# A change to a kernel

A Trainium2 kernel in Tile. Each change is traced through the code before it is run; then its result is given, and at the end why.

## The inputs

From the reference program:

~~~python
D_MODEL = 1024
BATCH = 1
SEQ = 2048
DEPTH = 1
GRID_W = 64
ATTN_HEADS = 8
HEAD_DIM = 64
ATTN_WIDTH = ATTN_HEADS * HEAD_DIM
WIN_ROWS = 8
WIN_COLS = 16
Q_COLS = 16
BAND_COLS = 2 * WIN_COLS
CONV_WIDTH = D_MODEL - ATTN_WIDTH
CONV_K = 31
IN_WIDTH = 3 * ATTN_WIDTH + 2 * CONV_WIDTH
N_EXPERTS = 16
EC_CAPACITY_FACTOR = 2
EXPERT_FF = 2048
NORM_EPS = 1e-6
kernel_name = "hybrid_natten_conformer_ec_moe_encoder"
_drawn_inputs = setup_inputs
def setup_inputs(seed: int = 0) -> dict:
    key = jax.random.key(seed)
    ks = jax.random.split(key, 20)
    f32 = jnp.float32
    nrm = lambda k, shape, scale: jax.random.normal(k, shape, f32) * scale
    gain = lambda k, shape: 1.0 + 0.02 * jax.random.normal(k, shape, f32)
    return {
        "x": jax.random.normal(ks[0], (BATCH, SEQ, D_MODEL), f32),
        "norm1_g": gain(ks[1], (DEPTH, D_MODEL)),
        "w_in": nrm(ks[2], (DEPTH, D_MODEL, IN_WIDTH), D_MODEL ** -0.5),
        "rpb": nrm(ks[3], (DEPTH, ATTN_HEADS, 2 * WIN_ROWS - 1, 2 * WIN_COLS - 1), 0.02),
        "conv_w": nrm(ks[4], (DEPTH, CONV_K, CONV_WIDTH), CONV_K ** -0.5),
        "conv_b": nrm(ks[5], (DEPTH, CONV_WIDTH), 0.02),
        "conv_ln_g": gain(ks[6], (DEPTH, CONV_WIDTH)),
        "conv_ln_b": nrm(ks[7], (DEPTH, CONV_WIDTH), 0.02),
        "attn_out_g": gain(ks[8], (DEPTH, ATTN_WIDTH)),
        "conv_out_g": gain(ks[9], (DEPTH, CONV_WIDTH)),
        "w_out": nrm(ks[10], (DEPTH, D_MODEL, D_MODEL), (2 * DEPTH * D_MODEL) ** -0.5),
        "norm2_g": gain(ks[11], (DEPTH, D_MODEL)),
        "w_router": nrm(ks[12], (DEPTH, D_MODEL, N_EXPERTS), D_MODEL ** -0.5),
        "w_gate": nrm(ks[13], (DEPTH, N_EXPERTS, D_MODEL, EXPERT_FF), D_MODEL ** -0.5),
        "w_up": nrm(ks[14], (DEPTH, N_EXPERTS, D_MODEL, EXPERT_FF), D_MODEL ** -0.5),
        "w_down": nrm(ks[15], (DEPTH, N_EXPERTS, EXPERT_FF, D_MODEL), (2 * DEPTH * EXPERT_FF) ** -0.5),
        "final_g": gain(ks[16], (D_MODEL,)),
    }
def setup_inputs(seed=0):
    import zlib
    import numpy as np
    out = dict(_drawn_inputs(seed))
    spreads = {}
    factors = {'norm1_g': 2.822,
     'rpb': 5.79,
     'conv_b': 3.305,
     'conv_ln_g': 4.918,
     'conv_ln_b': 5.644,
     'attn_out_g': 5.829,
     'conv_out_g': 5.747,
     'norm2_g': 5.831,
     'final_g': 2.859}
    for name, (base, spread) in spreads.items():
        noise = np.random.default_rng([zlib.crc32(name.encode()), seed]).standard_normal(out[name].shape)
        drawn = base * np.exp(spread * noise) if base else spread * noise
        out[name] = __import__('jax').numpy.asarray(drawn.astype(out[name].dtype))
    for name, factor in factors.items():
        out[name] = (out[name] * factor).astype(out[name].dtype)
    return out
~~~

## The kernel

This version passes the check below. Parts that the changes do not touch are left out, as marked.

~~~python
from contextlib import ExitStack
import concourse.bass as bass
import concourse.tile as tile
from concourse import mybir
from concourse.masks import make_identity
from concourse._compat import with_exitstack
F32 = mybir.dt.float32
F32R = mybir.dt.float32r
BF16 = mybir.dt.bfloat16
I32 = mybir.dt.int32
AF = mybir.ActivationFunctionType
ALU = mybir.AluOpType
AX = mybir.AxisListType
P = 128
T = 2048
D = 1024
H = 8
E = 16
FF = 2048
CAP = 256
EPS = 1e-6
NEG = -1.0e30
# ... lines 23 to 36 stand in the diff
PV_N = 144
C_ONES, C_TRI, C_IOTA, C_BASE, C_AUX = 0, 128, 256, 512, 528
C_N = 528 + 32
@with_exitstack
def kernel_body(
    ctx: ExitStack,
    tc: tile.TileContext,
    x: bass.AP,
    xT: bass.AP,
    w_in: bass.AP,
    tb: bass.AP,
    pv: bass.AP,
    rows: bass.AP,
# ... lines 50 to 56 left out
):
    nc = tc.nc
    ctx.enter_context(tc.manual_schedule())
    const = ctx.enter_context(tc.tile_pool(name="const", bufs=1))
    dram = ctx.enter_context(tc.tile_pool(name="dram", bufs=1, space=bass.MemoryType.DRAM))
# ... lines 62 to 64 left out
    big = ctx.enter_context(tc.tile_pool(name="big", bufs=N_SLOTS))
# ... lines 66 to 69 left out
    def slot(shape, dt=F32):
        return big.tile(shape, dt, tag="s", name=uid("s"))
    def e2(shape, dt=F32):
        return sm.tile(shape, dt, tag="e2", name=uid("e"))
    def col(n=1, dt=F32, tag="c"):
        return tiny.tile([P, n], dt, tag=f"{tag}{n}", name=uid("c"))
    def bank(shape, dt=F32):
        return psum.tile(shape, dt, tag="b", name=uid("b"))
    pe = [None]
    def mm(o, l, r, start, stop):
        pe[0] = nc.tensor.matmul(o, l, r, start=start, stop=stop)
    def tr(o, i, idt):
        pe[0] = nc.tensor.transpose(o, i, idt)
    def load(dst, src):
        i = nc.sync.dma_start(dst, src)
        tc.add_manual_dep(
            i.ins, pe[0].ins.name, mybir.DependencyInfo(mybir.DependencyClass.Sync, mybir.DependencyReason.DATA),
            reason="load order",
        )
    def mm3(o, lh, ll, rh, rl, start, stop):
        mm(o, lh, rh, start, False)
        mm(o, lh, rl, False, False)
        mm(o, ll, rh, False, stop)
    def split(hi, lo, src):
        nc.scalar.activation(hi, src, AF.Copy)
        nc.vector.tensor_tensor(lo, src, hi.bitcast(F32), op=ALU.subtract)
    ident = const.tile([P, P], F32, name="ident")
    make_identity(nc, ident)
    pv_sb = const.tile([P, PV_N], F32, tag="pv", name="pv_sb")
# ... lines 99 to 117 stand in the diff
    h2_scr = dram.tile([T, D], F32, name="h2_scr")
    hT = []
    def load_xT(c):
        ts_ = []
        for dh in range(2):
            t = slot([P, 4, 512])
            nc.sync.dma_start(
                t, xT[dh * 512 : (dh + 1) * 512, c * 512 : (c + 1) * 512].rearrange("(a p) t -> p a t", p=P)
            )
            ts_.append(t)
        return ts_
    def load_x(c):
        ts_ = []
        for hf in range(2):
            t = slot([P, 2, D])
            r0 = c * 512 + hf * 256
            nc.sync.dma_start(t, x[r0 : r0 + 256, :].rearrange("(a p) d -> p a d", p=P))
            ts_.append(t)
        return ts_
    def norm_scale(xs):
        ms = col(4, tag="ms")
        for j in range(4):
            t = xs[j // 2][:, j % 2, :]
            nc.scalar.activation(t, t, AF.Square, accum_out=ms[:, j : j + 1])
        return rsqrt_mean(ms, D, 4)
    def spread(r):
        rb = bank([P, 512])
        for j in range(4):
            tr(rb[:, j * P : (j + 1) * P], r[:, j : j + 1].to_broadcast([P, P]), ident)
        return rb
    def norm_apply(c, xt, rb):
        parts = [(slot([P, 4, 512], F32R), slot([P, 4, 512], F32R)) for _ in xt]
        def rest(k):
            dh, bs = k // 2, slice(2 * (k % 2), 2 * (k % 2) + 2)
            hi, lo = parts[dh]
            eng = nc.gpsimd if k == POOL_LO and c else nc.vector
            eng.tensor_tensor(out=lo[:, bs], in0=xt[dh][:, bs], in1=hi[:, bs].bitcast(F32), op=ALU.subtract)
        for k in range(4):
            dh, b = divmod(k, 2)
            v = xt[dh]
            for a in range(2 * b, 2 * b + 2):
                g = pv_sb[:, PV_G1 + dh * 4 + a : PV_G1 + dh * 4 + a + 1]
                nc.vector.scalar_tensor_tensor(v[:, a, :], v[:, a, :], g, rb, op0=ALU.mult, op1=ALU.mult)
            bs = slice(2 * b, 2 * b + 2)
            nc.scalar.activation(parts[dh][0][:, bs], v[:, bs], AF.Copy)
            if k:
                rest(k - 1)
        rest(3)
        hT.append(parts)
    def load_w(*cols):
        raw = const.tile([P, 8, 256], F32, tag="ab", name=uid("raw"))
        n = 256 // len(cols)
        for s, f0 in enumerate(cols):
# ... lines 171 to 174 left out
    def split_w(raw, s, eng=None):
        w = slot([P, 2, 8, P], F32R)
        v = raw[:, :, s * P : (s + 1) * P]
        nc.scalar.activation(w[:, 0], v, AF.Copy)
        (eng or nc.gpsimd).tensor_tensor(out=w[:, 1], in0=v, in1=w[:, 0].bitcast(F32), op=ALU.subtract)
        return w
    def proj(ps, w, c, permute=False):
        for d in range(8):
# ... lines 183 to 186 left out
            mm3(ps, w[:, 0, d, :], w[:, 1, d, :], rh, rl, d == 0, d == 7)
    fill, later = [], []
    now, credit = [0], [0.0]
    def pump(t):
        now[0] += t
        credit[0] += t
        while fill and credit[0] >= fill[0][0]:
            cost, f = fill.pop(0)
# ... lines 195 to 198 left out
        while later and later[0][0] <= now[0]:
            later.pop(0)[1]()
    def conv_block(i, u):
        a = slot([P, T])
        tap_w = lambda k: pv_sb[:, PV_CW + i * 31 + k : PV_CW + i * 31 + k + 1]
        def first():
            nc.vector.tensor_scalar(
                a, u, tap_w(15), pv_sb[:, PV_CB + i : PV_CB + i + 1], op0=ALU.mult, op1=ALU.add
            )
        def tap(k):
            sh = k - 15
            s, e = max(0, -sh), T - max(0, sh)
            nc.vector.scalar_tensor_tensor(
                a[:, s:e], u[:, s + sh : e + sh], tap_w(k), a[:, s:e], op0=ALU.mult, op1=ALU.add
            )
        def to_tokens(b):
            ps = bank([P, 4, P])
            for j in range(4):
                tr(ps[:, j, :], a[:, (b * 4 + j) * P : (b * 4 + j + 1) * P], ident)
            st = e2([P, 4, P])
            nc.scalar.activation(st, ps, AF.Copy)
            nc.scalar.dma_start(dw_scr[b, :, :, i * P : (i + 1) * P], st)
# ... lines 221 to 223 left out
        return [(1.3, first)] + [(2.3, lambda k=k: tap(k)) for k in range(31) if k != 15] + [(0, finish)]
    def a_or_g(w, c):
        ps = bank([P, 512])
        proj(ps, w, c)
        return ps
    def gate_a(i, u, wa, wg, c, between=None):
        pg = a_or_g(wg, c)
        sg = e2([P, 512])
# ... lines 232 to 235 left out
        nc.vector.tensor_tensor(u[:, c * 512 : (c + 1) * 512], pa, sg, op=ALU.mult)
    def q_part(b, w, c):
        ps = bank([P, 512])
        proj(ps, w, c, permute=True)
        hi, lo = e2([P, 512], F32R), e2([P, 512], F32R)
        nc.scalar.activation(hi, ps, AF.Copy, scale=0.125)
        nc.vector.scalar_tensor_tensor(lo, ps, 0.125, hi.bitcast(F32), op0=ALU.mult, op1=ALU.subtract)
        cs = slice(c * 512, (c + 1) * 512)
        nc.sync.dma_start(qh_scr[b * P : (b + 1) * P, cs].bitcast(F32), hi.bitcast(F32))
        nc.sync.dma_start(ql_scr[b * P : (b + 1) * P, cs].bitcast(F32), lo.bitcast(F32))
    def k_part(b, w, c):
        ps = bank([P, 512])
        proj(ps, w, c)
        hi, lo = e2([P, 512], F32R), e2([P, 512], F32R)
        split(hi, lo, ps)
        cs = slice(c * 512, (c + 1) * 512)
        nc.sync.dma_start(kh_scr[b * P : (b + 1) * P, cs].bitcast(F32), hi.bitcast(F32))
        nc.sync.dma_start(kl_scr[b * P : (b + 1) * P, cs].bitcast(F32), lo.bitcast(F32))
    def v_part(hh, wh, wl, t):
        c, j = divmod(t, 4)
        ps = bank([P, 256])
        for d in range(8):
# ... lines 258 to 271 stand in the diff
        for scr, o in ((qh_scr, (h % 2) * 64), (ql_scr, (1 - h % 2) * 64)):
# ... lines 273 to 279 stand in the diff
            load(kl.bitcast(F32), kl_scr[h * 64 : (h + 2) * 64, :].bitcast(F32))
# ... lines 281 to 296 stand in the diff
        kind, i = jobs[n]
        if kind == "a":
            raws[n] = load_w(2048 + i * P, 1536 + i * P)
        elif kind == "v":
            raws[n] = load_w(1024 + i * 256)
        elif i % 2 == 0:
            raws[n] = raws[n + 1] = load_w(512 * (kind == "k") + i * P)
    def prepare(n):
        kind, i = jobs[n]
        raw = raws.pop(n)
        if kind == "v":
            wh, wl = slot([P, 8, 256], F32R), slot([P, 8, 256], F32R)
            nc.scalar.activation(wh, raw, AF.Copy)
            nc.gpsimd.tensor_tensor(out=wl, in0=raw, in1=wh.bitcast(F32), op=ALU.subtract)
            ws[n] = (wh, wl)
# ... lines 312 to 327 left out
    u = slot([P, T])
# ... lines 329 to 341 left out
    for n, (kind, i) in enumerate(jobs):
        if n + 1 < len(jobs):
            fetch(n + 1)
        w = ws.pop(n)
        if kind == "a":
            u = slot([P, T])
        for c in range(4):
            if c == 2 and n + 1 < len(jobs):
                prepare(n + 1)
            if kind == "a":
                gate_a(i, u, w[1], w[0], c)
                pump(9.4)
            elif kind == "v":
                if i == 1 and c == 3:
                    break
                for t in range(4):
                    v_part(i, *w, c * 4 + t)
                    pump(2.5)
                if i == 1:
                    if c == 0:
# ... lines 362 to 375 stand in the diff
        ymv[c] = col(8, tag="mv")
        load(ys[c], dw_scr[c])
    def conv_stats(c, t):
        bst = col(6, tag="bs")
        nc.vector.bn_stats(bst, ys[c][:, t])
        nc.vector.bn_aggr(ymv[c][:, 2 * t : 2 * t + 2], bst)
    def conv_rstd(c):
        ymv[c, "r"] = rsqrt_mean(ymv[c].rearrange("p (r k) -> p r k", k=2)[:, :, 1], 1.0, 4)
    def conv_norm(c, t):
        y = ys[c][:, t]
        nc.vector.tensor_scalar(
            y, y, ymv[c][:, 2 * t : 2 * t + 1], ymv[c, "r"][:, t : t + 1], op0=ALU.subtract, op1=ALU.mult
        )
        nc.gpsimd.tensor_tensor(out=y, in0=y, in1=ln_gb[:, 0], op=ALU.mult)
        nc.gpsimd.tensor_tensor(out=y, in0=y, in1=ln_gb[:, 1], op=ALU.add)
    def conv_store(c):
        nc.gpsimd.dma_start(y_scr[c], ys[c])
    def wo_load(b):
        raw = slot([P, 2, D])
        load(raw, w_out[b * 256 : (b + 1) * 256, :].rearrange("(e p) f -> p e f", p=P))
        wo[b] = [None, None, raw]
    def wo_lead(b, s, k):
        if wo[b][0] is None:
            wo[b][0:2] = slot([P, 2, D], F32R), slot([P, 2, D], F32R)
        hi, lo, raw = (v[:, s, k * 512 : (k + 1) * 512] for v in wo[b])
        nc.gpsimd.tensor_scalar(hi, raw, pv_sb[:, PV_OG + b * 2 + s : PV_OG + b * 2 + s + 1], None, op0=ALU.mult)
    def wo_rest(b, s, k):
# ... lines 403 to 421 stand in the diff
        khv = kh.rearrange("p (r c) -> p r c", c=64)[:, r0 : r0 + nr, c0 : c0 + ncol]
# ... lines 423 to 488 stand in the diff
    def stage_y(t):
        ym[t] = e2([P, 512])
        nc.sync.dma_start(ym[t], y_scr[t // 4, :, t % 4])
    def stage_z(t):
        nc.scalar.activation(ym[t], ym[t], AF.Silu)
# ... lines 494 to 510 stand in the diff
            m = slot([P, 2, 2, 4, P], F32R)
            mc[t], mc[t + 1] = m[:, 0], m[:, 1]
        m = mc[t]
        ps = bank([P, 4, P])
# ... lines 515 to 531 stand in the diff
            r2s[t] = rsqrt_mean(ss[:, 0:1], D)
    def stage_h(t):
        xt = xm[t]
        nc.sync.dma_start(acc[t * P : (t + 1) * P, :], xt[:, 0])
        nc.vector.scalar_tensor_tensor(xt[:, 1], xt[:, 0], r2s.pop(t), g2, op0=ALU.mult, op1=ALU.mult)
        nc.sync.dma_start(h2_scr[t * P : (t + 1) * P, :], xt[:, 1])
    def stage_d(t):
        xt = xm.pop(t)
        if t % 2 == 0:
            hts[t] = slot([P, 2, 8, P])
            hts[t + 1] = hts[t][:, 1]
            hts[t] = hts[t][:, 0]
        ht = hts[t]
        for b in range(2):
            ps = bank([P, 4, P])
            for j in range(4):
                tr(ps[:, j, :], xt[:, 1, (b * 4 + j) * P : (b * 4 + j + 1) * P], ident)
            if b == 0:
                nc.scalar.activation(ht[:, 0:4], ps, AF.Copy)
            else:
                nc.vector.tensor_copy(ht[:, 4:8], ps)
    def stage_r(t):
        ht = hts.pop(t)
        lg = bank([P, E])
        for d in range(8):
            mm(lg, ht[:, d], wr[:, d, :], d == 0, d == 7)
        mx = col()
        nc.vector.tensor_reduce(mx, lg, axis=AX.X, op=ALU.max)
        ex = col(E, tag="ex")
        nc.vector.tensor_scalar(ex, lg, mx, None, op0=ALU.subtract)
        nc.gpsimd.tensor_tensor(out=ex, in0=euler, in1=ex, op=ALU.pow)
        exs[t] = ex
    def stage_s(t):
        ex = exs.pop(t)
        sx = col()
        nc.vector.tensor_reduce(sx, ex, axis=AX.X, op=ALU.add)
        rx = col()
        nc.vector.reciprocal(rx, sx)
        nc.vector.tensor_scalar(aff[:, t, :], ex, rx, None, op0=ALU.mult)
    row0, rk, wins = [], [], {}
    def stage_k(t):
        if t == 0:
            row0.append(slot([P, 16, P]))
            rk.append(bank([P, 16]))
            mm(rk[0], ones16, zero16, True, False)
        a = aff[:, t, 0:1]
        ps = bank([P, P])
        tr(ps, a.to_broadcast([P, P]), ident)
        row = row0[0][:, t]
        nc.scalar.activation(row, ps, AF.Copy)
        w = []
        for k in range((t + 7) // 8):
            n = min(8, t - 8 * k)
            g = e2([P, 8, P], BF16)
            nc.vector.tensor_scalar(
                g[:, :n], row0[0][:, 8 * k : 8 * k + n], a, None, op0=ALU.is_lt, op1=ALU.add,
                accum_out=cnt[:, t, k : k + 1],
            )
            w += [g[:, j] for j in range(n)]
        eq, g = e2([P, P]), e2([P, P], BF16)
        nc.vector.scalar_tensor_tensor(eq, row, a, tri, op0=ALU.is_equal, op1=ALU.mult)
        nc.vector.scalar_tensor_tensor(g, row, a, eq, op0=ALU.is_lt, op1=ALU.add)
        wins[t] = w + [g]
    def stage_l(t):
# ... lines 596 to 602 stand in the diff
    for c in range(4):
        o = 12 * c
        on(o, lambda c=c: conv_load(c))
        for t in range(4):
            on(o + 7 + t, lambda c=c, t=t: conv_stats(c, t))
            on(o + 12 + t, lambda c=c, t=t: conv_norm(c, t))
        on(o + 10, lambda c=c: conv_rstd(c))
        on(o + 16, lambda c=c: conv_store(c))
    for b in range(4):
        on((58, 66, 90, 106)[b], lambda b=b: wo_load(b))
        for n in range(4):
# ... lines 614 to 655 stand in the diff
    nc.vector.tensor_copy(small[:, 0 : 2 * P], cs_t[:, C_ONES : C_ONES + 2 * P])
    ones16, tri = small[:, 0:P], small[:, P : 2 * P]
    levels = const.tile([P, 15], I32, name="levels")
    nc.vector.tensor_copy(levels, cs_t[:, C_IOTA + 1 : C_IOTA + 16])
    zero16 = small[:, 2 * P : 2 * P + 16]
    nc.vector.memset(zero16, 0.0)
    cnt = const.tile([P, 16, 2], F32, name="cnt")
    nc.vector.memset(cnt, 0.0)
    def gate_parts(ts_, e0, g):
        rest = e2([P, 16, g])[:, ts_]
        av = aff[:, ts_, e0 : e0 + g]
        gv = [aux[:, ts_, e0 : e0 + g, 2 + k] for k in range(3)]
        nc.vector.tensor_copy(gv[0], av)
        nc.vector.tensor_tensor(rest, av, gv[0], op=ALU.subtract)
        nc.vector.tensor_copy(gv[1], rest)
        nc.vector.tensor_tensor(gv[2], rest, gv[1], op=ALU.subtract)
    def route(e0, g, bits):
        thr = const.tile([P, g], I32, name=uid("thr"))
# ... lines 674 to 677 left out
        def offer(b, nb):
# ... lines 679 to 682 left out
            nc.vector.tensor_tensor(
                cand, thr[:, :].unsqueeze(1).to_broadcast([P, k, g]), lv[:, :].unsqueeze(2).to_broadcast([P, k, g]),
                op=ALU.bitwise_or,
            )
            ge = e2([P, k, g, 16], BF16)
            nc.vector.tensor_tensor(
                ge, aff[:, :, e0 : e0 + g].rearrange("p t e -> p e t").unsqueeze(1).to_broadcast([P, k, g, 16]),
                cand.bitcast(F32).unsqueeze(3).to_broadcast([P, k, g, 16]), op=ALU.is_ge,
            )
            red = tiny.tile([P, k, g], BF16, tag=f"red{e0}", name=uid("rd"), bufs=2)
            with nc.allow_low_precision("counts up to 16"):
                nc.vector.tensor_reduce(red, ge, axis=AX.X, op=ALU.add)
            state["red"] = red
        def count(b, nb):
            tot = bank([P, (1 << nb) - 1, g])
            mm(tot, ones16, state["red"], True, True)
            state["tot"] = tot
        def take(b, nb):
# ... lines 701 to 704 left out
            with nc.allow_low_precision("counts up to 15"):
                nc.vector.tensor_reduce(keep, kf.rearrange("p k g -> p g k"), axis=AX.X, op=ALU.add)
# ... lines 707 to 709 left out
        while b:
            nb = min(bits, b)
            b -= nb
            def step(b=b, nb=nb, prev=prev):
                if prev is None:
# ... lines 715 to 721 left out
        def choose():
            take(*prev)
            sel = e2([P, 2, 17, g], BF16)
            state["sel"] = sel
            for k, op in ((0, ALU.is_gt), (1, ALU.is_equal)):
                nc.vector.tensor_tensor(
                    sel[:, k, 0:16], av, thr.bitcast(F32).unsqueeze(1).to_broadcast([P, 16, g]), op=op,
                )
            nc.vector.memset(sel[:, :, 16], 0.0)
        def before():
            sel = state["sel"]
            pre = bank([P, 2, 17, g])
            mm(pre, tri, sel, True, False)
            for t in range(16):
                mm(
                    pre[:, :, t + 1 : 17], ones16, sel[:, :, t].unsqueeze(2).to_broadcast([P, 2, 16 - t, g]),
# ... lines 738 to 740 left out
        def place():
# ... lines 742 to 744 left out
            pg, pe_, ke = e2([P, 16, g]), e2([P, 16, g]), e2([P, 16, g])
            nc.vector.scalar_tensor_tensor(pg, pre[:, 0, 0:16], -BIG, sel[:, 0, 0:16], op0=ALU.add, op1=ALU.mult)
            nc.vector.tensor_tensor(pe_, pre[:, 1, 0:16], ngt[:, :].unsqueeze(1).to_broadcast([P, 16, g]), op=ALU.add)
            nc.vector.scalar_tensor_tensor(ke, pe_, float(CAP), sel[:, 1, 0:16], op0=ALU.is_lt, op1=ALU.mult)
            nc.vector.scalar_tensor_tensor(pe_, pe_, -BIG, ke, op0=ALU.add, op1=ALU.mult)
            nc.vector.scalar_tensor_tensor(slots[:, :, e0 : e0 + g], pg, BIG, pe_, op0=ALU.add, op1=ALU.add)
            gate_parts(slice(0, 16), e0, g)
        return steps + [(choose, before), (place, lambda: None)]
    ids, gates, hot = {}, {}, {}
    def one_hot(e, ts_):
        if e not in hot:
            hot[e] = slot([P, 16, 256], BF16)
        for t in ts_:
            nc.vector.tensor_scalar(hot[e][:, t], iota, slots[:, t, e : e + 1], None, op0=ALU.is_equal)
    def make_list(e):
        oh = hot.pop(e)
        lp = bank([P, 2, 8])
        for hf in range(2):
            for t in range(16):
                mm(lp[:, hf, 0:5], oh[:, t, hf * P : (hf + 1) * P], aux[:, t, e, :], t == 0, t == 15)
        ls = col(12, tag="ls")
        l3 = ls.rearrange("p (h k) -> p h k", h=2)
        nc.vector.tensor_copy(l3[:, :, 0:5], lp[:, :, 0:5])
        idx = [col(1, I32, tag="idx") for _ in range(2)]
        for hf in range(2):
            nc.vector.scalar_tensor_tensor(
                idx[hf], l3[:, hf, 0:1], float(P), l3[:, hf, 1:2], op0=ALU.mult, op1=ALU.add
            )
        gt = col(2, tag="gt")
        nc.vector.tensor_tensor(gt, l3[:, :, 3], l3[:, :, 4], op=ALU.add)
        nc.vector.tensor_tensor(gt, gt, l3[:, :, 2], op=ALU.add)
        ids[e], gates[e] = idx, gt
    xs_raw, xsT = {}, {}
    def gather_rows(dst, src, idx):
        for hf in range(2):
            nc.gpsimd.indirect_dma_start(
                out=dst[:, hf, :], out_offset=None, in_=src,
                in_offset=bass.IndirectOffsetOnAxis(ap=idx[hf][:, :1], axis=0),
            )
    def gather(e):
        xs_raw[e] = slot([P, 2, D])
        gather_rows(xs_raw[e], h2_scr[:, :], ids[e])
    def turn(e, b):
        if b == 0:
            xsT[e] = (slot([P, 8, 256], F32R), slot([P, 8, 256], F32R))
        hi, lo = xsT[e]
        ps = bank([P, 2, 256])
        for hf in range(2):
            for j in range(2):
                d = b * 2 + j
                tr(ps[:, j, hf * P : (hf + 1) * P], xs_raw[e][:, hf, d * P : (d + 1) * P], ident)
        split(hi[:, b * 2 : b * 2 + 2], lo[:, b * 2 : b * 2 + 2], ps)
    raw_w, hl_w = {}, {}
    def load_part(u, part):
        e, k = divmod(u, 8)
        fs = slice(k * 256, (k + 1) * 256)
        if part < 2:
            raw = slot([P, 8, 256])
            load(raw, (w_gate, w_up)[part][e][:, fs].rearrange("(d p) f -> p d f", p=P))
        else:
            raw = slot([P, 2, D])
            load(raw, w_down[e][fs, :].rearrange("(c p) m -> p c m", p=P))
        raw_w[u, part] = raw
    def split_part(u, part, k):
        if k == 0:
            shape = [P, 8, 256] if part < 2 else [P, 2, D]
            hl_w[u, part] = (slot(shape, F32R), slot(shape, F32R))
        split(*(v.rearrange("p a b -> p (a b)")[:, k * 1024 : (k + 1) * 1024] for v in (*hl_w[u, part], raw_w[u, part])))
        if k == 1 and 0 < u < NU - 2:
            load_part(u + 2, part)
    hid = {}
    accs = {}
    def up_chunk(e, j):
        u = e * 8 + j // 2
        xh, xl = xsT[e]
        fs = slice((j % 2) * P, (j % 2 + 1) * P)
        ps = bank([P, 2, 256])
        for i in range(2):
            wh, wl = hl_w[u, i]
            for d in range(8):
                mm3(ps[:, i], wh[:, d, fs], wl[:, d, fs], xh[:, d], xl[:, d], d == 0, d == 7)
        return ps
    def act_chunk(e, j, ps):
        s = e2([P, 256])
        nc.scalar.activation(s, ps[:, 0], AF.Silu)
        nc.vector.tensor_tensor(s, s, ps[:, 1], op=ALU.mult)
        h = e2([P, 2, 256], F32R)
        split(h[:, 0], h[:, 1], s)
        hid[e, j] = h
    def down_chunk(e, j):
        if j == 0:
            accs[e] = [bank([P, 512]) for _ in range(4)]
        h = hid.pop((e, j))
        wh, wl = hl_w[e * 8 + j // 2, 2]
        for m in range(2):
            ms = slice(m * P, (m + 1) * P)
            for n in range(2):
                ns = slice(n * 512, (n + 1) * 512)
                mm3(
                    accs[e][m * 2 + n], h[:, 0, ms], h[:, 1, ms], wh[:, j % 2, ns], wl[:, j % 2, ns],
                    j == 0, j == 15,
                )
    def finish_expert(e):
        eo = slot([P, 2, D])
        for m in range(2):
            for n in range(2):
                dst = eo[:, m, n * 512 : (n + 1) * 512]
                g = gates[e][:, m : m + 1]
                if n == 0:
                    nc.scalar.activation(dst, accs[e][m * 2 + n], AF.Copy, scale=g)
                else:
                    nc.vector.tensor_scalar(dst, accs[e][m * 2 + n], g, None, op0=ALU.mult)
            nc.gpsimd.indirect_dma_start(
                out=acc[:, :], out_offset=bass.IndirectOffsetOnAxis(ap=ids[e][m][:, :1], axis=0),
                in_=eo[:, m, :], in_offset=None, compute_op=ALU.add,
# ... lines 860 to 896 stand in the diff
        if t >= 1:
            stage_r(t - 1)
        if t >= 2:
            stage_l(t - 2)
        if t >= 11:
            load_part(*((0, 0), (0, 1), (0, 2), (1, 0), (1, 1))[t - 11])
    base = e2([P, 48])
    nc.sync.dma_start(base, cst[:, C_BASE : C_BASE + 48])
    load_part(1, 2)
    stage_h(15)
    tables = const.tile([P, 4 * D], BF16, tag="ab", name="tables")
    iota = tables[:, 0:256]
    aux = tables[:, 256 : 256 + 16 * E * 5].rearrange("p (t e k) -> p t e k", t=16, e=E)
    slots = tables[:, 256 + 16 * E * 5 : 256 + 16 * E * 7].bitcast(F32).rearrange("p (t e) -> p t e", e=E)
# ... lines 911 to 913 left out
    nc.vector.tensor_copy(
        aux[:, :, :, 0:2], base[:, 16:48].rearrange("p (t k) -> p t k", k=2).unsqueeze(2).to_broadcast([P, 16, E, 2]),
    )
    stage_k(14)
    gate_parts(slice(0, 15), 0, 1)
# ... lines 919 to 925 left out
    c0 = col(16, tag="ct")
    nc.vector.tensor_tensor(c0, cnt[:, :, 0], cnt[:, :, 1], op=ALU.add)
    nc.vector.tensor_tensor(c0, base[:, 0:16], c0, op=ALU.subtract)
    nc.vector.tensor_tensor(slots[:, :, 0], c0, rk[0], op=ALU.add)
    one_hot(0, range(16))
    gate_parts(slice(15, 16), 0, 1)
# ... lines 932 to 937 left out
    for part in range(3):
        load_part(2, part)
    todo, early = {}, {}
    def at(j, f, when=todo):
        when.setdefault(j, []).append(f)
    def steps_at(j, steps):
        for k, (f, g) in enumerate(steps):
            at(j + k, f)
            at(j + k + 1, g, early)
# ... lines 947 to 949 left out
    def final_load(t):
        y = slot([P, 2, D])
        nc.sync.dma_start(y[:, 0], acc[t * P : (t + 1) * P, :])
        fin[t] = y
    def final_norm(t):
        y = fin[t]
        ss = col(2, tag="ss")
        nc.scalar.activation(y[:, 1], y[:, 0], AF.Square, accum_out=ss[:, 0:1])
        fin[t, "r"] = rsqrt_mean(ss[:, 0:1], D)
    def final_store(t):
        y = fin.pop(t)
        nc.vector.scalar_tensor_tensor(y[:, 1], y[:, 0], fin.pop((t, "r")), last["fg"], op0=ALU.mult, op1=ALU.mult)
        nc.sync.dma_start(out[t * P : (t + 1) * P, :], y[:, 1])
    last = {}
    def last_begin():
        last["fg"] = slot([P, D])
        nc.sync.dma_start(last["fg"], rows[T : T + D].partition_broadcast(P))
        last["mine"] = slot([P, 2, D])
        gather_rows(last["mine"], acc[:, :], ids[E - 1])
    for e in range(1, E):
        j = (e - 1) * 16 + {1: 9, 2: 10}.get(e, 4)
        at(j, lambda e=e: one_hot(e, range(8)))
        at(j + 1, lambda e=e: one_hot(e, range(8, 16)))
        at(j + 2, lambda e=e: make_list(e))
        at(j + 2, lambda e=e: gather(e))
        for b in range(4):
            at(e * 16 - 2 + b // 2, lambda e=e, b=b: turn(e, b))
    at((E - 1) * 16 + 1, last_begin)
    for t in range(16):
        j = (E - 1) * 16 + 2 + t * 3 // 4
        at(j, lambda t=t: final_load(t))
        at(j + 1, lambda t=t: final_norm(t))
        at(j + 2, lambda t=t: final_store(t))
    for jj in range(E * 16 + 1):
        e, j = divmod(jj, 16)
        u = jj // 2
        ps = up_chunk(e, j) if e < E else None
        for f in early.pop(jj, []):
# ... lines 988 to 990 left out
        if jj:
            down_chunk(*divmod(jj - 1, 16))
# ... lines 993 to 996 left out
        for f in todo.pop(jj, []):
# ... lines 998 to 1002 left out
    mine, fg = last["mine"], last["fg"]
    res = slot([P, 2, D])
    for m in range(2):
        ss = col(2, tag="fs")
        for n in range(2):
            ns = slice(n * 512, (n + 1) * 512)
            nc.vector.scalar_tensor_tensor(
                mine[:, m, ns], accs[e][m * 2 + n], gates[e][:, m : m + 1], mine[:, m, ns], op0=ALU.mult, op1=ALU.add
# ... lines 1011 to 1021 left out
def _bias_index():
# ... lines 1023 to 1026 left out
    for cv, ncol in enumerate(CV_COLS):
        cb, c0 = ((0, 0), (1, 8), (3, 40))[cv]
        off = TB_OFF[cv]
        for rv, nr in enumerate(RV_ROWS):
            rg, r0 = ((0, 0), (1, 4), (3, 20))[rv]
            q_r, q_c = (rg * 8 + qr)[:, None, None], (cb * 16 + qc)[:, None, None]
            k_r, k_c = (r0 + np.arange(nr))[None, :, None], (c0 + np.arange(ncol))[None, None, :]
            rs = np.clip(q_r - 4, 0, 24)
            cs = np.clip(q_c - 8, 0, 48)
            ok = (k_r >= rs) & (k_r < rs + 8) & (k_c >= cs) & (k_c < cs + 16)
            at = (k_r - q_r + 7) * 31 + (k_c - q_c + 15)
# ... lines 1038 to 1100 left out
~~~

## The check

Each version is built for the chip and then run in the instruction-level simulator with its race detector on. The run must end, and the outputs must be finite and agree with the reference within bounds. A version can fail by a data race, a semaphore race, a deadlock, NaN or inf, wrong values, a read of memory that it has not written, or a refusal by the build. The simulator fills memory that was never written with NaN and refuses most reads of bytes that still belong to an earlier tile. Tile gives a tile its slot at its first write; tiles of one tag take their slots in the order in which the code first writes them, while other ready work may be reordered; a deadlock over slots is found when the kernel is built.

## Change 1, to the kernel above

~~~diff
--- before.py
+++ after.py
@@ -23,14 +23,14 @@
 BIG = 1024.0
 EULER = 2.718281828459045
 N_SLOTS = 22
-PT_DVE = 2
-PT_END = 116
+NORM_POOL = 2
 POOL_LO = 1
 LAG = 9
 RG = [(0, 0, 12), (1, 4, 16), (1, 12, 16), (2, 20, 12)]
 RV_ROWS = [12, 16, 12]
 CB = [(0, 0, 24), (1, 8, 32), (1, 24, 32), (2, 40, 24)]
 CV_COLS = [24, 32, 24]
+CBO = [0, 3, 1, 2]
 TB_OFF = [0, 1920, 960]
 TB_W = 3200
 PV_G1, PV_CW, PV_CB, PV_OG = 0, 8, 132, 136
@@ -99,19 +99,22 @@
     nc.sync.dma_start(pv_sb, pv)
     nhalf = const.tile([P, 8], F32, name="nhalf")
     nc.gpsimd.memset(nhalf, -0.5)
+    one = const.tile([P, 1], F32, name="one")
+    nc.gpsimd.memset(one, 1.0)
     euler = const.tile([P, E], F32, name="euler")
     nc.gpsimd.memset(euler, EULER)
-    def rsqrt_mean(ss, n, k=1):
+    def rsqrt_mean(ss, n, k=1, r=None):
         a = col(k)
         nc.vector.tensor_scalar(a, ss, 1.0 / n, EPS, op0=ALU.mult, op1=ALU.add)
-        r = col(k)
+        if r is None:
+            r = col(k)
         nc.gpsimd.tensor_tensor(out=r, in0=a, in1=nhalf[:, :k], op=ALU.pow)
         return r
     qh_scr = dram.tile([H * 64, T], F32R, name="qh_scr")
     ql_scr = dram.tile([H * 64, T], F32R, name="ql_scr")
     kh_scr = dram.tile([H * 64, T], F32R, name="kh_scr")
     kl_scr = dram.tile([H * 64, T], F32R, name="kl_scr")
-    v_scr = dram.tile([H, 4, 64, 8, 64], F32, name="v_scr")
+    v_scr = dram.tile([H, 4, 64, 8, P], F32R, name="v_scr")
     dw_scr = dram.tile([4, P, 4, 512], F32, name="dw_scr")
     y_scr = dram.tile([4, P, 4, 512], F32, name="y_scr")
     acc = dram.tile([T, D], F32, name="acc")
@@ -258,14 +261,16 @@
             lh = hT[c][d // 4][0][:, d % 4, j * P : (j + 1) * P]
             ll = hT[c][d // 4][1][:, d % 4, j * P : (j + 1) * P]
             mm3(ps, lh, ll, wh[:, d, :], wl[:, d, :], d == 0, d == 7)
-        st = e2([P, 4, 64])
-        nc.scalar.activation(st, ps.rearrange("p (h d) -> p h d", h=4), AF.Copy)
+        st = e2([P, 4, P], F32R)
+        parts = st.rearrange("p (a b) (k d) -> p a (b k) d", b=2, k=2)
+        split(parts[:, :, 0::3], parts[:, :, 1:3], ps.rearrange("p (a b d) -> p a b d", a=2, b=2))
         r0 = 2 * (t % 2)
         nc.scalar.dma_start(
-            v_scr[hh * 4 : (hh + 1) * 4, r0 : r0 + 2, :, t // 2, :].rearrange("h r c d -> (r c) h d"), st
+            v_scr[hh * 4 : (hh + 1) * 4, r0 : r0 + 2, :, t // 2, :].rearrange("h r c d -> (r c) h d").bitcast(F32),
+            st.bitcast(F32),
         )
     heads = {}
-    tbs = {}
+    tbs, vts = {}, {}
     def load_qk(h):
         qt = slot([P, T], F32R)
         hs = slice(h * 64, (h + 1) * 64)
@@ -273,7 +278,7 @@
             load(qt[o : o + 64].bitcast(F32), scr[hs].bitcast(F32))
         kh = slot([P, T], F32R)
         load(kh.bitcast(F32), kh_scr[hs].bitcast(F32).unsqueeze(0).to_broadcast([2, 64, T]))
-        heads[h] = [qt, kh, None, None]
+        heads[h] = [qt, kh, None]
     def load_kl(h):
         if h % 2 == 0:
             kl = slot([P, T], F32R)
@@ -281,16 +286,17 @@
         else:
             kl = heads[h - 1][2]
         heads[h][2] = kl
-    def load_v(h):
-        vt = slot([P, 32, 64])
-        for cb, (_, c0, ncol) in enumerate(CB):
-            load(vt[: 4 * ncol, cb * 8 : cb * 8 + 8, :], v_scr[h, :, c0 : c0 + ncol])
-        heads[h][3] = vt
-    def load_tb(h):
-        for k, (o, w) in enumerate(((0, TB_OFF[1]), (TB_OFF[1], TB_W - TB_OFF[1]))):
-            t = slot([P, w])
-            load(t, tb[h, :, o : o + w])
-            tbs[h, k] = t
+    def load_v(h, k):
+        vt = slot([P, 2, 8, P], F32R)
+        for j, cb in enumerate(CBO[2 * k : 2 * k + 2]):
+            _, c0, ncol = CB[cb]
+            load(vt[: 4 * ncol, j].bitcast(F32), v_scr[h, :, c0 : c0 + ncol].bitcast(F32))
+            vts[h, cb] = vt[:, j]
+    def load_tb(h, k):
+        o, w = ((0, TB_OFF[1]), (TB_OFF[1], TB_W - TB_OFF[1]))[k]
+        t = slot([P, w])
+        load(t, tb[h, :, o : o + w])
+        tbs[h, k] = t
     jobs = [("q", 1), ("a", 1), ("q", 2), ("q", 3), ("a", 2), ("k", 0), ("k", 1), ("a", 3), ("k", 2), ("k", 3), ("v", 0), ("v", 1)]
     ws, raws = {}, {}
     def fetch(n):
@@ -362,14 +368,15 @@
                         load_qk(0)
                         load_kl(0)
                     elif c == 1:
-                        load_tb(0)
-                        load_v(0)
+                        load_tb(0, 0)
+                        load_tb(0, 1)
+                        load_v(0, 0)
             else:
                 (q_part if kind == "q" else k_part)(i, w[0], c)
                 pump(4.4)
         if kind == "a":
             fill += conv_block(i, u)
-    attn = [slot([P, 4, 512]) for _ in range(4)]
+    attn = [slot([P, T]) for _ in range(4)]
     ys, ymv, wo = {}, {}, {}
     def conv_load(c):
         ys[c] = slot([P, 4, 512])
@@ -403,19 +410,18 @@
         hi, lo, raw = (v[:, s, k * 512 : (k + 1) * 512] for v in wo[b])
         g = pv_sb[:, PV_OG + b * 2 + s : PV_OG + b * 2 + s + 1]
         nc.vector.scalar_tensor_tensor(lo, raw, g, hi.bitcast(F32), op0=ALU.mult, op1=ALU.subtract)
-    tiles = [(h, rg, cb) for h in range(H) for rg in range(4) for cb in range(4)]
-    st_p, st_pt, sums, outs = {}, {}, {}, {}
-    asq, ara = {}, {}
+    tiles = [(h, cb, rg) for h in range(H) for cb in CBO for rg in range(4)]
+    st_p, st_ps, pts, sums, outs = {}, {}, {}, {}, {}
     def scores(i):
-        h, rg, cb = tiles[i]
+        h, cb, rg = tiles[i]
         cv, c0, ncol = CB[cb]
         rv, r0, nr = RG[rg]
-        if cb == 0:
-            sums[h, rg] = (col(4, tag="nm"), col(4, tag="rs"))
+        if rg == 0:
+            sums[h, cb] = (col(4, tag="nm"), col(4, tag="rs"))
         bt = tbs[h, cv % 2]
         boff = TB_OFF[cv] % TB_OFF[1] + sum(RV_ROWS[:rv]) * ncol
         n = nr * ncol
-        qt, kh, kl, vt = heads[h]
+        qt, kh, kl = heads[h]
         off = (h % 2) * 64
         qs = slice((rg * 4 + cb) * P, (rg * 4 + cb + 1) * P)
         ps = bank([P, 512])
@@ -423,66 +429,79 @@
         klv = kl.rearrange("p (r c) -> p r c", c=64)[off : off + 64, r0 : r0 + nr, c0 : c0 + ncol]
         mm(ps[:, :n], qt[:, qs], khv, True, False)
         mm(ps[:, :n], qt[off : off + 64, qs], klv, False, True)
-        nm, rs_ = sums[h, rg]
+        nm, rs_ = sums[h, cb]
         s = e2([P, 512])
         nc.vector.tensor_tensor_reduce(
             out=s[:, :n], in0=ps[:, :n], in1=bt[:, boff : boff + n], scale=-1.0, scalar=3.0e38,
-            op0=ALU.add, op1=ALU.min, accum_out=nm[:, cb : cb + 1],
+            op0=ALU.add, op1=ALU.min, accum_out=nm[:, rg : rg + 1],
         )
         nc.scalar.activation(
-            s[:, :n], s[:, :n], AF.Exp, bias=nm[:, cb : cb + 1], scale=-1.0, accum_out=rs_[:, cb : cb + 1]
+            s[:, :n], s[:, :n], AF.Exp, bias=nm[:, rg : rg + 1], scale=-1.0, accum_out=rs_[:, rg : rg + 1]
         )
         st_p[i] = s
+    def normed(i):
+        h, cb, rg = tiles[i]
+        n = RG[rg][2] * CB[cb][2]
+        s, rs_ = st_p[i], sums[h, cb][1]
+        ri = col(1, tag="ri")
+        nc.vector.reciprocal(ri, rs_[:, rg : rg + 1])
+        eng = nc.gpsimd if i % NORM_POOL else nc.vector
+        eng.tensor_scalar(s[:, :n], s[:, :n], ri, None, op0=ALU.mult)
+    def places(v, rg):
+        if rg == 0:
+            return v[:, 0:5:2].unsqueeze(1)
+        if rg == 3:
+            return v[:, 11:16:2].unsqueeze(1)
+        return v[:, 3 + (rg - 1) * 4 : 9 + (rg - 1) * 4].rearrange("p (a b) q -> p a b q", a=2)[:, :, 0::2]
     def transposes(i):
-        h, rg, cb = tiles[i]
+        h, cb, rg = tiles[i]
         nk = 4 * CB[cb][2]
         nch = RG[rg][2] // 4
         s = st_p.pop(i)
-        ps = bank([P, 512])
+        ps = bank([P, 4, P])
         for c in range(nch):
-            tr(ps[:nk, c * P : (c + 1) * P], s[:, c * nk : (c + 1) * nk], ident)
-        pt = e2([P, 512])
-        if i % 5 < PT_DVE or i >= PT_END:
-            nc.vector.tensor_copy(pt[:nk, : nch * P], ps[:nk, : nch * P])
-        else:
-            nc.scalar.activation(pt[:nk, : nch * P], ps[:nk, : nch * P], AF.Copy)
-        st_pt[i] = pt
+            tr(ps[:nk, c], s[:, c * nk : (c + 1) * nk], ident)
+        if rg == 0:
+            pts[h, cb] = (slot([P, 16, P], F32R), slot([P, 16, P], F32R))
+        hi, lo = (places(v[:nk], rg) for v in pts[h, cb])
+        src = ps[:nk, :nch].rearrange("p (a b) q -> p a b q", b=nch // hi.shape[1])
+        nc.scalar.activation(hi, src, AF.Copy)
+        st_ps[i] = (hi, lo, src)
+    def rests(i):
+        hi, lo, src = st_ps.pop(i)
+        nc.vector.tensor_tensor(lo, src, hi.bitcast(F32), op=ALU.subtract)
     def values(i):
-        h, rg, cb = tiles[i]
+        h, cb, k = tiles[i]
         nk = 4 * CB[cb][2]
-        rc0, nch = RG[rg][1] // 4, RG[rg][2] // 4
-        pt = st_pt.pop(i)
-        vt = heads[h][3]
-        if cb == 0:
-            outs[h, rg] = bank([P, 4, 64])
-        o = outs[h, rg]
-        for c in range(nch):
-            mm(
-                o[:, cb], pt[:nk, c * P : (c + 1) * P], vt[:nk, cb * 8 + rc0 + c, :], c == 0, c == nch - 1,
-            )
-        if cb == 3:
-            ri = col(4, tag="ri")
-            nc.vector.reciprocal(ri, sums[h, rg][1])
-            nc.vector.tensor_tensor(
-                attn[rg][:, :, h * 64 : (h + 1) * 64], o, ri[:, :].unsqueeze(2).to_broadcast([P, 4, 64]), op=ALU.mult
-            )
-    def attn_sumsq(rg, cb):
-        if cb == 0:
-            asq[rg] = col(4, tag="as")
-        junk = e2([P, 512])
-        nc.scalar.activation(junk, attn[rg][:, cb], AF.Square, accum_out=asq[rg][:, cb : cb + 1])
-    def attn_rms(rg):
-        ara[rg] = rsqrt_mean(asq[rg], 512, 4)
-    def attn_scale(rg, cb):
-        eng = nc.gpsimd if rg < 1 else nc.vector
-        eng.tensor_scalar(attn[rg][:, cb], attn[rg][:, cb], ara[rg][:, cb : cb + 1], None, op0=ALU.mult)
+        if k == 0:
+            outs[h, cb] = bank([P, 4, P])
+        o, vt = outs[h, cb], vts[h, cb]
+        for g in ((0, 1, 2), (3, 4), (5, 6), (7,))[k]:
+            r0, nr = ((0, 1), (0, 2), (0, 2), (1, 2), (1, 2), (2, 2), (2, 2), (3, 1))[g]
+            at = 15 if g == 7 else 2 * g
+            for p, part in enumerate(pts[h, cb]):
+                nc_mm = nc.tensor.matmul(
+                    o[:, r0 : r0 + nr], vt[:nk, g], part[:nk, at : at + nr],
+                    start=g == 0 and p == 0, stop=g == 7 and p == 1, skip_group_check=True,
+                )
+                pe[0] = nc_mm
+        if k == 3:
+            del pts[h, cb]
+            a = (h % 2) * 64
+            mine, rest = slice(a, a + 64), slice(64 - a, 128 - a)
+            t = e2([P, 4, P])
+            nc.scalar.activation(t[mine], o[rest], AF.Copy)
+            dst = attn[h // 2][mine].rearrange("p (r b c) -> p r b c", b=4, c=16)[:, :, cb]
+            ov, tv = (v[mine].rearrange("p g (r c) -> p (g r) c", c=16) for v in (outs.pop((h, cb)), t))
+            nc.vector.tensor_tensor(dst, ov, tv, op=ALU.add)
     gains = const.tile([P, 2 * D], F32, tag="ab", name="gains")
     nc.scalar.dma_start(gains, rows[0:2048].partition_broadcast(P))
     ln_gb, g2 = gains[:, 0:D].rearrange("p (a d) -> p a d", a=2), gains[:, D : 2 * D]
     wr = const.tile([P, 8, E], F32, name="wr")
     nc.scalar.dma_start(wr, w_router.rearrange("p (d e) -> p d e", d=8))
     aff = const.tile([P, 16, E], F32, name="aff")
-    ma, mc, ym, yr, xm, hts, r2s, exs = {}, {}, {}, {}, {}, {}, {}, {}
+    ranorm, rcnorm = (const.tile([P, 16], F32, name=n) for n in ("ranorm", "rcnorm"))
+    ma, mc, ym, yr, xm, hts, r2s, exs, ara = {}, {}, {}, {}, {}, {}, {}, {}, {}
     def stage_x(t):
         xm[t] = slot([P, 2, D])
         nc.sync.dma_start(xm[t][:, 0], x[t * P : (t + 1) * P, :])
@@ -494,17 +513,23 @@
         junk = e2([P, 512])
         ss = col(2, tag="ys")
         nc.scalar.activation(junk, ym[t], AF.Square, accum_out=ss[:, 0:1])
-        yr[t] = rsqrt_mean(ss[:, 0:1], 512)
-    def stage_w(t):
-        nc.vector.tensor_scalar(ym[t], ym[t], yr.pop(t), None, op0=ALU.mult)
-    def stage_a(rg, cb):
-        if cb == 0:
-            ma[rg] = (slot([P, 4, 512], F32R), slot([P, 4, 512], F32R))
-        ps = bank([P, 4, P])
-        for j in range(4):
-            tr(ps[:, j, :], attn[rg][:, cb, j * P : (j + 1) * P], ident)
-        hi, lo = (v.rearrange("p j (r k c) -> p j r k c", r=8, k=4)[:, :, :, cb] for v in ma[rg])
-        split(hi, lo, ps.rearrange("p j (r c) -> p j r c", r=8))
+        yr[t] = rsqrt_mean(ss[:, 0:1], 512, r=rcnorm[:, t : t + 1])
+    def stage_a(u):
+        ts_ = slice(u * 256, (u + 1) * 256)
+        m = slot([P, 2, 4, 256], F32R)
+        for b in range(4):
+            nc.scalar.activation(m[:, 0, b], attn[b][:, ts_], AF.Copy)
+            nc.vector.tensor_tensor(m[:, 1, b], attn[b][:, ts_], m[:, 0, b].bitcast(F32), op=ALU.subtract)
+        for t in range(2):
+            ma[2 * u + t] = m[:, :, :, t * P : (t + 1) * P]
+    def stage_q(t):
+        sq = e2([P, 4, P])
+        for b in range(4):
+            nc.scalar.activation(sq[:, b], attn[b][:, t * P : (t + 1) * P], AF.Square)
+        ps = bank([P, 2])
+        for b in range(4):
+            mm(ps[:, 0:1], sq[:, b], one, b == 0, b == 3)
+        ara[t] = rsqrt_mean(ps[:, 0:1], 512, r=ranorm[:, t : t + 1])
     def stage_b(t):
         y = ym.pop(t)
         if t % 2 == 0:
@@ -515,17 +540,19 @@
         for j in range(4):
             tr(ps[:, j, :], y[:, j * P : (j + 1) * P], ident)
         split(m[:, 0], m[:, 1], ps)
-    def stage_c(t, n, halfway=None):
-        mh, ml = ma[t // 4]
-        ts_, ns = slice((t % 4) * P, (t % 4 + 1) * P), slice(n * 512, (n + 1) * 512)
-        ps = bank([P, 512])
-        for e in range(8):
-            if e == 4 and halfway:
-                halfway()
-            wh, wl = wo[e // 2][0:2]
-            lh, ll = (mh[:, e, ts_], ml[:, e, ts_]) if e < 4 else (mc[t][:, 0, e - 4], mc[t][:, 1, e - 4])
-            mm3(ps, lh, ll, wh[:, e % 2, ns], wl[:, e % 2, ns], e == 0, e == 7)
-        nc.vector.tensor_tensor(xm[t][:, 0, ns], ps, xm[t][:, 0, ns], op=ALU.add)
+    def stage_c(t, n, first=0):
+        ns = slice(n * 512, (n + 1) * 512)
+        for part in range(2):
+            ps = bank([P, 512])
+            for e in range(4):
+                wh, wl = wo[(0 if part else 2) + e // 2][0:2]
+                lh, ll = (v[:, k, e] for v in ((ma if part else mc)[t],) for k in range(2))
+                mm3(ps, lh, ll, wh[:, e % 2, ns], wl[:, e % 2, ns], e == 0, e == 3)
+            if part == 0 and n == 0:
+                stage_q(t)
+            nc.vector.scalar_tensor_tensor(
+                xm[t][:, 0, ns], ps, (ara if part else yr)[t], xm[t][:, 0, ns], op0=ALU.mult, op1=ALU.add
+            )
         if n:
             ss = col(2, tag="ss")
             nc.scalar.activation(xm[t][:, 1], xm[t][:, 0], AF.Square, accum_out=ss[:, 0:1])
@@ -596,7 +623,7 @@
         for j, g in enumerate(wins.pop(t)):
             mm(rk[0][:, j : j + 1], g, ones16[:, 0:1], False, j == t == 15)
     NT_ = len(tiles)
-    LS, LT = 4, 2
+    LS, LT = 6, 2
     beside = {}
     def on(i, *fs):
         beside.setdefault(i, []).extend(fs)
@@ -614,42 +641,45 @@
             i = (68, 76, 98, 114)[b] + (2 * n if b < 3 else n)
             on(i, lambda b=b, n=n: wo_lead(b, n // 2, n % 2))
             on(i + 2, lambda b=b, n=n: wo_rest(b, n // 2, n % 2))
-    for cb in range(4):
-        on(116 + cb, lambda cb=cb: attn_sumsq(0, cb))
-        on(120 + cb, lambda cb=cb: attn_scale(0, cb))
-        on(123 + cb, lambda cb=cb: stage_a(0, cb))
-    on(119, lambda: attn_rms(0))
     on(112, lambda: stage_y(0), lambda: stage_y(1))
-    on(114, lambda: stage_x(0))
-    on(116, lambda: stage_x(1))
+    on(119, lambda: stage_x(0))
+    on(121, lambda: stage_x(1))
     on(120, lambda: stage_y(2))
     on(124, lambda: stage_z(0))
     on(125, lambda: stage_z(1))
-    on(126, lambda: stage_w(0))
-    on(127, lambda: stage_w(1))
+    on(127, lambda: stage_b(0))
     for i in range(-LS, NT_):
-        if i < 0:
+        if -4 <= i < 0:
             v_part(1, *w, 16 + i)
             pump(100)
-        if i + LS < NT_:
-            h, rg, cb = tiles[i + LS]
-            k = rg * 4 + cb
+        if 0 <= i + LT < NT_:
+            transposes(i + LT)
+        j = i + LS
+        if j < NT_:
+            h, k = divmod(j, 16)
+            if k == 3:
+                load_v(h, 1)
             if h + 1 < H:
-                if k == 1:
-                    load_tb(h + 1)
                 if k == 3:
                     load_qk(h + 1)
                 if k == 5:
                     load_kl(h + 1)
-                if k == 7:
-                    load_v(h + 1)
-            scores(i + LS)
+                if k == 8:
+                    load_tb(h + 1, 0)
+                if k == 13:
+                    load_v(h + 1, 0)
+            if h and k == 0:
+                load_tb(h, 1)
+            scores(j)
+        if 0 <= j - 1 < NT_:
+            normed(j - 1)
         if 0 <= i + LT < NT_:
-            transposes(i + LT)
+            rests(i + LT)
         if i >= 0:
             values(i)
         for f in beside.pop(i, []):
             f()
+    stage_a(0)
     cs_t = e2([P, 512])
     nc.sync.dma_start(cs_t, cst[:, 0:512])
     small = const.tile([P, 2 * PV_N], BF16, tag="pv", name="small")
@@ -860,37 +890,24 @@
             )
     NU = E * 8
     order = [(p_, k) for p_ in range(3) for k in range(2)]
-    stage_c(0, 0, lambda: stage_b(0))
     for t in range(0, 16):
-        if t + 2 < 16:
-            stage_x(t + 2)
         if t + 3 < 16:
             stage_y(t + 3)
         if t + 1 < 16:
             stage_b(t + 1)
-        rg, tt = t // 4 + 1, t % 4
-        if rg < 4:
-            for cb in ((), (0,), (1,), (2, 3))[tt]:
-                stage_a(rg, cb)
-            if tt == 0:
-                for cb in range(4):
-                    attn_sumsq(rg, cb)
-                attn_rms(rg)
+        if t % 2 == 1 and t < 15:
+            stage_a((t + 1) // 2)
         if t >= 1:
             stage_h(t - 1)
         if t + 2 < 16:
             stage_z(t + 2)
         if t >= 2:
             stage_s(t - 2)
-        if t:
-            stage_c(t, 0)
-        if t + 2 < 16:
-            stage_w(t + 2)
-        if rg < 4:
-            for cb in ((0,), (1,), (2, 3), ())[tt]:
-                attn_scale(rg, cb)
+        stage_c(t, 0)
         if t >= 1:
             stage_d(t - 1)
+        if t + 2 < 16:
+            stage_x(t + 2)
         if t >= 2:
             stage_k(t - 2)
         stage_c(t, 1)
~~~

### Trace

1. Hunks in order.
 - Constants: `PT_DVE`/`PT_END` go; `NORM_POOL`, `CBO` arrive.
 - `one` tile, `r=` in `rsqrt_mean`, `v_scr` widened to `[H, 4, 64, 8, P]` F32R.
 - `v_part` splits V into hi/lo halves; `load_v(h, k)` and `load_tb(h, k)` load halves, tag "s".
 - `attn` becomes four feature-major `[P, T]` slots.
 - Tiles run `(h, cb, rg)`; `normed`, `places`, `rests` are new; `values` accumulates one bank per (h, cb).
 - `ranorm`/`rcnorm`; `stage_w`, `attn_*` go; `stage_q` is new; `stage_a(u)` and `stage_c` are rewritten.
 - LS is 6, the attention loop is reordered, and `stage_x(t + 2)` moves later.

2. V layout. `"p (a b) (k d) -> p a (b k) d"` has b stride 128 and k stride 64, so bk steps 64. `0::3` gives even-head half 0 and odd-head half 1 (hi); `1:3` gives the other two (lo). Both are [P,2,2,64], as is the `ps` view. The DRAM view (r c) merges since r = 64 × c stride; [128,4,128] matches `st`. `load_v(0, 0)` is issued while job ("v",1) still runs, but head 0 belongs to job ("v",0), which is finished in program order; heads 4 to 7 are fetched long after `v_part` 15.

3. Does every value chunk find its probabilities? Chunk g sits at 2g (g=7 at 15). `places`: rg 0 → 0,2,4; rg 1 → 3,5,6,8; rg 2 → 7,9,10,12; rg 3 → 11,13,15. g=1 reads 2,3, g=3 reads 6,7, g=6 reads 12,13, g=7 reads 15. All agree with RG: chunks 0-2, 1-4, 3-6, 5-7. `values` k=0 reads rg 1, whose `transposes`/`rests` ran one iteration earlier (LT=2); k=2 reads rg 3 likewise. Partitions stop at `nk` on both write and read, so no unwritten byte is met.

4. Accumulation with a single start. `start=g == 0 and p == 0` covers columns 0:128 only; later matmuls reach columns 128:512 with no start. The Trainium skill's PSUM page says a first matmul clears written bits of the whole 2 KiB bank over the quadrants written, and a startless one overwrites where clear. The output has 128 partitions, so all four quadrants are cleared; columns 128:256 overwrite at g=1 p=0 and add at p=1. For g=3, r0=1, nr=2: column group 1 adds, group 2 is fresh. No second start falls in the bank.

5. Output combination. Even head: hi product on partitions 0-63, lo on 64-127; `t[mine]` takes `o[rest]` through ScalarE, then VectorE adds with `ov` in PSUM and `tv` in SBUF, one PSUM input. Odd head mirrors it: mine 64:128, rest 0:64. `dst` and `ov` are both [64,32,16]. Only the written half of `t` is read.

6. Normalisation. `normed(j - 1)` follows `scores(j)`; tile i+2 is normalised at iteration i-3, before `transposes(i + 2)`. Its last call is j=128, i=122, outside the `j < NT_` test. Odd tiles use GpSimd on SBUF operands only. `rs_` is read per column after the Exp that accumulates it.

7. Bias tables. cb 0 and 3 have cv 0, 2 → table 0; cb 1, 2 have cv 1 → table 1. CBO puts 0, 3 first, so `load_tb(h, 1)` at k=0 is ahead of its use at k=8, and `load_tb(h+1, 0)` at k=8 follows the last use of table 0.

8. Can 22 slots deadlock in attention? At i=94: attn 3, wo 4+1 raw, head 6 q/k/kl 3, tables 2, next qk 2, v 3, probabilities 4: 22. At i=110: attn 4, wo 6+1, q/k/kl 3, tables 2, v 3, probabilities 4: 23. The hi of tile 112 takes the 22nd; its lo, written on VectorE in `rests(112)`, must wait. What frees a slot is `values(111)` on TensorE (old pair, `v(6,1)`). Ahead of it stand `transposes(113)`, normalised at i=108, and `scores(117)`, needing only a bank. Its own lo was written at i=109. VectorE's wait is not in its path: a stall, not a cycle.

9. At i=118 the sum is attn 4, wo 8+raw, 3, table 1, v 2, probabilities 4: again 23. `wo_rest` at 119 sits behind `rests(120)` on VectorE, so raw cannot free it. `values(119)` can: `transposes(121)` was normalised at 116, `rests(119)` ran at 117, and `scores(125)` needs a bank while ps 120, 121 and one output bank are held. The PSUM pool depth is not printed, yet eight banks exist. i=79 (`load_kl(6)`) likewise waits only for `values(79)`.

10. Output stage operands. `mc[t]` and `ma[t]` are both [P,2,4,128], so `v[:, k, e]` is [P,128]. Part 0 pairs conv with wo 2, 3; part 1 pairs attention with wo 0, 1. `yr[t]` comes from `stage_z(t)`; `ara[t]` from `stage_q(t)` inside part 0 of n=0, before part 1 reads it. The row scale commutes with the product, so dropping `stage_w` loses nothing. `stage_q` sums squares over 128 partitions of four blocks against `one`, dividing by 512: the right mean.

11. Slots in the t loop, where attn now lives to `stage_q(15)`. Start of t=13: attn 4, wo 8, xm 3, ma 1, mc 1, row 1, loads 2 = 20; `stage_b(14)` 21, `stage_a(7)` 22. `stage_d(12)` wants a 23rd for `hts`. Its eight transposes go to two PSUM banks without needing `ht`, and `stage_h(12)`'s stores precede `stage_x(15)` on the sync queue, so xm[12] frees and closes it. `stage_x(15)` then waits on `stage_c(13, 1)`, which needs neither it nor later loads. Afterwards t=14 and t=15 stay within 22.

12. Prefetch. `stage_x(t + 2)` still runs two trips before `stage_c`; 0 and 1 come from 119, 121.

13. Small tiles. `one`, `ranorm`, `rcnorm` add under 200 bytes per partition; the pool totals are left out. The pair is named separately, in the way `ident` and `euler` are; how an untagged tile in a generator is tagged cannot be read here.

14. Weighing. No certain fault appears. The riskiest new access is the startless writes to columns 128:512 of `o`, closed by the bank-wide clear of `start=g == 0 and p == 0`. Slot pressure at i=110, 118 and t=13 exceeds 22, but each release is independent of the waiter. A pass is forecast, with slot deadlock as the remaining doubt.

Verdict before the run: it passes the check (chance of passing: 74 in 100).

### Result

The version passed the check.

## Why change 1 passed

A near version deadlocked:

~~~text
DeadlockException: Deadlock detected!
Tile s1506_8351 (needed by I-8352, InstActivation from kernel.py::521) is waiting for a slot of tag 's' of pool 'big' (bufs=22); all of that tag's slots are held by s1085_6224, s1086_6225, s1201_6794, s1415_7884, s1442_8029, s1444_8033, s1446_8041, s1473_8188, s1474_8190, s1502_8339, s1503_8341, s1504_8343, s325_3270, s326_3271, s327_3272, s328_3273, s805_5158, s806_5159, s853_5345, s854_5346, s989_5856, s990_5857.
If the tiles on a line above must be live at the same time, raise bufs= for their tag or give some of them another tag.
  line 1114, in kernel: with _tile.TileContext(nc) as tc:
~~~

From that version to this one:

~~~diff
--- before.py
+++ after.py
@@ -892,6 +892,4 @@
     order = [(p_, k) for p_ in range(3) for k in range(2)]
     for t in range(0, 16):
-        if t + 2 < 16:
-            stage_x(t + 2)
         if t + 3 < 16:
             stage_y(t + 3)
@@ -909,4 +907,6 @@
         if t >= 1:
             stage_d(t - 1)
+        if t + 2 < 16:
+            stage_x(t + 2)
         if t >= 2:
             stage_k(t - 2)
~~~

The pass turns on slots at t=13. With `stage_x(t + 2)` placed after `stage_d(t - 1)`, attn 4, wo 8, row 1, xm 12 to 14, ma 1, mc 1 and two weight loads make 20. `stage_b(14)` is the 21st and `stage_a(7)` the 22nd. `stage_d(12)` then waits for its `hts` slot. Its transposes read `xt[:, 1]` into banks without `ht`, so xm[12] is freed.

The near version issued `stage_x(15)` at the top of that trip. Its 22 holders fit attn 4 (`s325` to `s328`), wo 8 (`s805` to `s1086`), row `s1201`, xm 12 to 15 (`s1415`, `s1442`, `s1474`, `s1503`), mc `s1444` and `s1504`, ma `s1446`, and loads `s1473` and `s1502`. `s1506_8351` is likely the `m` of `stage_a(7)`; the message names no function.

The cycle is likely this: `stage_a(7)` holds up ScalarE, whose instructions `tc.manual_schedule()` keeps in written order, so the Square in `stage_q(13)` cannot run. TensorE stops at `mm(ps[:, 0:1], sq[:, b], one, ...)`, and the transposes of `stage_d(12)` that free xm[12] stand behind it. The deciding rule, from the message: a first write needs a free slot among 22. The run shows that the position of `stage_x` decides.

On a chip. No chip run of this version is shown, and a pass in the simulator leaves that open.

The trace in hindsight. The forecast was right. Step 11 decided it: 20 at the start of t=13, 22 after `stage_a(7)`, and xm[12] released by transposes that need no `hts` slot. Steps 8 and 9 recount to 23 at i=110 and i=118, and the build found no cycle there. Step 9 rested on a PSUM pool depth that is not printed, step 13 on the tagging of the pair made in a generator; the pass settles both for this checker. The trace did not ask what `stage_x` at the top of the trip would have cost; the near run shows it.

To carry over. When a change lengthens tile lifetimes in a full pool, count slots at each first write, and check that what frees the next slot is not queued behind the waiting instruction, as an early prefetch can make it.
